# A change to a kernel

A Trainium2 kernel in raw Bass. Each change is traced through the code before it is run; then its result is given, and at the end why.

## The inputs

From the reference program:

~~~python
D_MODEL = 1024
BATCH = 1
SEQ = 512
DEPTH = 2
N_EVEN = (DEPTH + 1) // 2
N_ODD = DEPTH // 2
MEM_LEN = 256
NORM_EPS = 1e-6
MLA_HEADS = 8
MLA_NOPE = 64
MLA_ROPE = 32
MLA_QK = MLA_NOPE + MLA_ROPE
MLA_V = 64
MLA_Q_RANK = 384
MLA_KV_RANK = 256
ROPE_BASE = 10000.0
Q_BLOCK = 128
RW_HEADS = 8
RW_HEAD = 64
RW_DIM = RW_HEADS * RW_HEAD
RW_DECAY_LORA = 64
RW_AAA_LORA = 64
RW_GATE_LORA = 128
RW_LN_EPS = 64e-5
MLA_IN = MLA_Q_RANK + MLA_KV_RANK + MLA_ROPE
RW_IN = 3 * RW_DIM + RW_DECAY_LORA + RW_AAA_LORA + RW_GATE_LORA
EVEN_IN = MLA_IN + RW_IN
EVEN_MIX = MLA_HEADS * MLA_V + RW_DIM
SSM_INNER = 2 * D_MODEL
SSM_HEAD = 64
SSM_HEADS = SSM_INNER // SSM_HEAD
SSM_GROUPS = 4
SSM_STATE = 128
SSM_CONV = 4
SSM_CHUNK = 256
SSM_CONV_DIM = SSM_INNER + 2 * SSM_GROUPS * SSM_STATE
ODD_IN = SSM_INNER + SSM_CONV_DIM + SSM_HEADS
X_HEADS = 4
X_HEAD = 128
X_DIM = X_HEADS * X_HEAD
FFN_HIDDEN = -((-8 * D_MODEL) // (3 * 256)) * 256
CHUNK = 64
HEAD_DIM = 64
H_SPARSE = 8
def setup_inputs(seed=0):
    out = dict(first_inputs(seed))
    for name, value in second_inputs(seed + 1).items():
        if name != "x":
            out[name + "_2"] = value
    return out
def setup_inputs(seed=0):
    import zlib
    import numpy as np
    out = dict(_drawn_inputs(seed))
    spreads = {}
    factors = {'mla_q_norm': 6.497,
     'mla_kv_norm': 4.877,
     'mla_q_hnorm': 6.539,
     'mla_k_hnorm': 7.034,
     'rw_a0': 2.773,
     'rw_ln_b': 4.328,
     'ssm_conv_b': 2.854,
     'xa_norm_x': 6.011,
     'xa_norm_mem': 4.43,
     'xa_q_hnorm': 6.008,
     'xa_k_hnorm': 6.376,
     'mod_b_2': 4.435,
     'norm1_g_2': 7.006,
     'norm2_g_2': 5.481,
     'forget_bias_2': 2.905,
     'conv_b_2': 8.0,
     'final_g_2': 2.729}
    for name, (base, spread) in spreads.items():
        noise = np.random.default_rng([zlib.crc32(name.encode()), seed]).standard_normal(out[name].shape)
        drawn = base * np.exp(spread * noise) if base else spread * noise
        out[name] = jnp.asarray(drawn.astype(out[name].dtype))
    for name, factor in factors.items():
        out[name] = (out[name] * factor).astype(out[name].dtype)
    return out
~~~

## The kernel

This version passes the check below. Parts that the changes do not touch are left out, as marked.

~~~python
from contextlib import ExitStack
import numpy as np
import concourse.bass as bass
from concourse import mybir
F32 = mybir.dt.float32
F32R = mybir.dt.float32r
I32 = mybir.dt.int32
ALU = mybir.AluOpType
ACT = mybir.ActivationFunctionType
AX = mybir.AxisListType.X
ds = bass.ds
P = 128
S = 512
ST = S // P
D = 1024
DT = D // P
EPS = 1e-6
NEG = -1e30
MEM = 256
MT = MEM // P
H_MLA, NOPE, ROPE, V_MLA = 8, 64, 32, 64
QK = NOPE + ROPE
Q_RANK, KV_RANK = 384, 256
RW = 512
RT = RW // P
CH = 64
# ... lines 27 to 33 left out
HD = 64
N_TOK = 2768
# ... lines 36 to 39 left out
A_X, A_H, A_RING = 0, 4096, 8192
A_CONST = A_RING + 2 * SLOT
A_WORK = A_CONST + 5760
A_END = 53150
SLICE = 512
# ... lines 45 to 50 stand in the diff
        self.view = W.rearrange("(t p) n -> p t n", p=P)
        self.widths, self.tokens = list(widths), tokens
        self.parts = []
        at = col0
        for width in self.widths:
            if pair:
                self.parts.append([(0, at, width // 2), (width // 2, at + pair, width // 2)])
# ... lines 58 to 63 left out
    def tiles(self, c):
        return self.tokens or -(-self.widths[c] // P)
class Unit:
    def __init__(self, job, c, t0, n, slot):
        self.job, self.c, self.t0, self.n, self.slot = job, c, t0, n, slot
class Link:
    def __init__(self, eng, sem):
        self.eng, self.sem, self.base, self.n = eng, sem, 0, 0
# ... lines 72 to 79 left out
class K:
    def __init__(self, nc, ctx, dram):
        self.nc, self.dram = nc, dram
        kept = nc.sbuf_base
        self.A = ctx.enter_context(nc.sbuf_tensor("kept", [P, A_WORK], F32))
        work = nc.sbuf_base
# ... lines 86 to 88 left out
        self.W = ctx.enter_context(nc.sbuf_tensor("work", [P, A_END - A_WORK], F32))
        assert nc.sbuf_base == work + 4 * (A_END - A_WORK)
        self.PS = ctx.enter_context(nc.psum_tensor("banks", [P, 8, 512], F32))
# ... lines 92 to 95 left out
        self.X = self.view(A_X, 8, 512)
# ... lines 97 to 121 left out
    def const(self, *dims):
        off = self.const_at
        self.const_at += int(np.prod(dims))
        assert self.const_at <= A_WORK, self.const_at
        return self.view(off, *dims)
# ... lines 127 to 156 left out
    def keep_busy(self, pe, bank, n):
        for _ in range(n):
            pe.matmul(self.PS[:, bank, 0:P], self.ident, self.ones, start=True, stop=True)
# ... lines 160 to 167 left out
        self.free = list(k.pools[k.parity])
# ... lines 169 to 178 left out
    def signals(self, n):
        out, self.free = self.free[:n], self.free[n:]
        return out if n > 1 else out[0]
class Opened:
    N = 2
    def __init__(self, k, job, halves_at):
        self.k, self.job = k, job
        self.halves = k.split_view(halves_at, SLOTS, 2, SLICE)
    def signals(self, st):
        self.rounded = st.signals(1)
# ... lines 189 to 193 left out
    def scalar(self, act):
        for s in range(self.N):
# ... lines 196 to 198 left out
            act.activation(self.weights(s, 0), self.source(s), ACT.Copy).then_inc(self.rounded, 1)
# ... lines 200 to 204 left out
class Stream:
# ... lines 206 to 210 left out
        self.slices, self.chunks, tiles = [], [], 0
        for job, finish, hi, lo in jobs:
# ... lines 213 to 218 left out
        first = jobs[0][0].slice0
        for job, finish, _hi, _lo in jobs:
# ... lines 221 to 224 left out
        return next(q for q, chunk in enumerate(self.chunks) if chunk[0] is job)
    def bank(self, q, j):
        job, c = self.chunks[q][:2]
        if job.tokens:
            return self.k.PS[:, q % 2 * 4 + j, 0:job.widths[c]]
        return self.k.PS[0:min(P, job.widths[c] - j * P), q % 2 * 4 + j, :]
    def await_tile(self, eng, q, j):
        eng.wait_ge(self.tile_done, self.chunks[q][3] + j + 1)
    def await_slice(self, eng, s):
        q, job, c, t = self.slices[s][:4]
        if t == job.KT - 1:
            self.await_tile(eng, q, job.tiles(c) - 1)
# ... lines 237 to 239 left out
        job, c = self.slices[s][1:3]
        return self.halves[:, s % SLOTS, half, 0:job.widths[c]]
    def source(self, s):
        job, c, t = self.slices[s][1:4]
        u = job.unit_of[c, t]
        return self.k.unit_view(u)[:, t - u.t0, :]
    def tensor(self, pe):
# ... lines 247 to 249 left out
        k.keep_busy(pe, 7, self.idle_first)
        for s, (q, job, c, t, finish, hi, lo) in enumerate(self.slices):
            if s >= self.opened:
                pe.wait_ge(self.rounded, s - self.opened + 1)
            finish.ready(pe, c, t)
            if t == 0 and q >= 2:
# ... lines 256 to 274 stand in the diff
                finish.tensor_end(pe)
            else:
                finish.tensor(pe, c, t)
        for part in self.closing:
            part.tensor(pe)
    def round_slice(self, act, s):
        q, job, c, t = self.slices[s][:4]
# ... lines 282 to 286 left out
        act.activation(self.weights(s, 0), self.source(s), ACT.Copy).then_inc(self.rounded, 1)
# ... lines 288 to 291 left out
    def walk(self, ahead, side, rate, beside=iter(())):
        pending = []
# ... lines 294 to 296 left out
        for part in self.opening:
            work = side(part, None, None)
            for later in work:
                if later:
                    pending.append(work)
                    break
        for s, (q, job, c, t, finish, _hi, _lo) in enumerate(self.slices):
            if c == 0 and t == finish.flush:
                for work in pending:
# ... lines 306 to 314 stand in the diff
                try:
                    next(pending[0])
                    left -= 1
                except StopIteration:
                    pending.pop(0)
            next(beside, None)
        for work in (*pending, beside, *(side(part, None, None) for part in self.closing)):
# ... lines 322 to 324 left out
        for _job, finish, _hi, _lo in self.jobs:
# ... lines 326 to 332 left out
    def run(self):
        k = self.k
        with k.stage() as st:
# ... lines 336 to 360 left out
            @st.block.vector
            def _(dve):
                self.vector(dve)
            for part in parts:
# ... lines 365 to 370 stand in the diff
        self.freed = st.signals(1)
    def ready(self, pe, c, t):
        if self.after and c == 0:
            self.after.await_high(pe, t)
# ... lines 375 to 390 left out
    def __init__(self, dst, after=None, flush=None, side=None, beside=None):
        self.dst, self.after, self.flush, self.side, self.beside = dst, after, flush, side, beside
    def signals(self, st):
        self.freed = st.signals(1)
        if self.side:
            self.side.signals(st)
# ... lines 397 to 413 left out
class Halves:
    def __init__(self, T, src, hi, lo, after=None):
        self.T, self.src, self.hi, self.lo, self.after = T, src, hi, lo, after
    def signals(self, st):
        self.rounded, self.halved = st.signals(2)
    def tensor(self, pe):
        pass
    def scalar(self, act, q, c):
        for t in range(self.T):
            act.activation(self.hi(t), self.src(t), ACT.Copy).then_inc(self.rounded, 1)
            yield
    def vector(self, dve, link, q, c):
        for t in range(self.T):
            dve.wait_ge(self.rounded, t + 1)
            dve.tensor_tensor(self.lo(t), self.src(t), self.hi(t), ALU.subtract).then_inc(self.halved, 1)
# ... lines 429 to 435 left out
class Rms:
    def __init__(self, k, T, src, gain, halves, squares_at, n_squares, rows_at, tmp, n_tmp, dim, shift=None):
        self.k, self.T, self.src, self.gain, self.shift, self.turn = k, T, src, gain, shift, 0
        self.split = halves is not None
        if self.split:
            self.hi, self.lo = halves
        self.dim, self.tmp, self.n_tmp = dim, tmp, n_tmp
# ... lines 443 to 454 stand in the diff
         self.halved, self.folded) = (norm.squared, norm.summed, norm.averaged, norm.rooted, norm.inverted, norm.spread,
                                      norm.scaled, norm.rounded, norm.halved, norm.folded)
    def tiles(self, t):
        return self.turn * self.T + t
    def square_at(self, t):
        if not self.n_folded:
            return self.sq[:, t % self.n_squares, :]
        return self.sq[:, 1 + (t - 1) % (self.n_squares - 1) if t else 0, :]
    def square(self, act, t):
        if self.n_folded:
            if t >= self.n_squares:
                act.wait_ge(self.folded, t - self.n_squares + 1)
# ... lines 467 to 472 stand in the diff
            dve.wait_ge(self.folded, self.turn * (self.n_folded - 1) + t - 1)
        total = self.square_at(0)
        dve.tensor_tensor(total, total, self.square_at(t), ALU.add).then_inc(self.folded, 1)
    def sum(self, pe, t, bank):
        pe.wait_ge(self.squared, self.tiles(t + 1))
        self.add_up(pe, t, bank, t == 0, t == self.T - 1)
    def sum_folded(self, pe, bank):
        pe.wait_ge(self.folded, (self.turn + 1) * (self.n_folded - 1))
        self.add_up(pe, 0, bank, True, self.n_folded == self.T)
    def add_up(self, pe, t, bank, first, last):
        self.bank = bank
        squares = self.square_at(t)
        for i in range(ST):
            m = pe.matmul(bank[:, i * P:(i + 1) * P], squares[:, i * P:(i + 1) * P], self.k.ones,
                          start=first and i == 0, stop=last and i == ST - 1)
        m.then_inc(self.summed, 1)
    def spread_roots(self, pe, bank):
# ... lines 490 to 502 stand in the diff
            ins = act.activation(self.hi(t), src, ACT.Copy)
        else:
            ins = act.activation(self.hi(t), src, ACT.Identity, bias=self.shift(t))
        ins.then_inc(self.rounded, 1)
    def rest(self, dve, t):
        dve.wait_ge(self.rounded, self.tiles(t + 1))
        src = self.tmp(t % self.n_tmp)
# ... lines 510 to 515 left out
    def finish_scalar(self, act, steps=1):
        self.root_of(act)
        for _ in range(steps):
            yield
        for t in range(self.T if self.split else 0):
            self.round(act, t)
            yield
    def roots(self, dve, link):
        dve.wait_ge(self.summed, (self.turn + 1) * self.n_sums)
        sums = self.bank.rearrange("p (t n) -> p t n", n=P)[:, :, 0]
        dve.tensor_scalar(self.mean, sums, 1.0 / self.dim, EPS, ALU.mult, ALU.add).then_inc(self.averaged, 1)
        dve.wait_ge(self.rooted, self.turn + 1)
        inverse_root(dve, link, self.mean, self.root, self.t, self.inverted)
# ... lines 529 to 541 stand in the diff
                self.rest(dve, t - 1)
            yield
    def await_high(self, eng, t):
        eng.wait_ge(self.rounded, self.tiles(t + 1))
    def await_half(self, eng, t):
        eng.wait_ge(self.halved, self.tiles(t + 1))
class RowsLater(Rms):
# ... lines 549 to 555 left out
    def finish_scalar(self, act, steps=1):
        for t in range(self.T):
            self.round(act, t)
            yield
    def finish_vector(self, dve, link):
        for t in range(self.T + 1):
            if t < self.T:
                if t >= self.n_tmp:
                    dve.wait_ge(self.halved, t - self.n_tmp + 1)
                dve.tensor_scalar(self.tmp(t % self.n_tmp), self.src(t), self.gain(t), None, ALU.mult).then_inc(self.scaled, 1)
# ... lines 566 to 568 left out
        dve.wait_ge(self.summed, 1)
# ... lines 570 to 573 left out
class NormRest:
    def __init__(self, rms):
        self.rms = rms
    def signals(self, st):
        self.rms.signals(st)
# ... lines 579 to 584 left out
    def vector(self, dve, link, q, c):
        yield from self.rms.scale(dve)
    def more(self, block):
        pass
class AddToX(Finish):
    RIDES = 6
    FOLDED = 6
    def __init__(self, k, rms=None, gate=None, after=None, flush=None, ahead=None, rider=None, rms_later=False):
# ... lines 593 to 598 stand in the diff
        self.added = st.signals(1)
        if self.rms:
# ... lines 601 to 608 stand in the diff
            self.rider.await_added(eng, self.RIDES)
    def sums_bank(self):
        assert self.job.tiles(1) < 4
        return self.k.PS[:, (self.stream.first_chunk(self.job) + 1) % 2 * 4 + 3, :]
    def tensor(self, pe, c, t):
        if self.ahead and c == 0 and t == 5:
            self.ahead.multiply(pe, len(self.ahead.job.widths) - 1)
        if self.rider and c == 1 and t == self.job.KT - 3:
            self.rider.multiply(pe, self.RIDES, self.k.PS[:, self.stream.first_chunk(self.job) % 2 * 4, :])
    def tensor_end(self, pe):
        if self.rms_later:
            self.rms.sums_bank = self.sums_bank()
        elif self.rms:
            q2 = self.stream.first_chunk(self.job) + 2
# ... lines 623 to 635 stand in the diff
                self.rms.square(act, self.first(c) + j)
# ... lines 637 to 654 stand in the diff
                self.rms.fold(dve, t)
                yield
        if self.rider and c == 0:
            yield from self.rider.vector(dve, link, self.RIDES, self.k.PS[:, q % 2 * 4, :])
        if self.rms and c == len(self.job.widths) - 1:
            yield from self.rms.finish_vector(dve, link)
class Rider:
    STEPS = DT + 3
    HALF = DT // 2
    def __init__(self, k, l, slot_at, sum_at):
        cc, bc = k.cols["c_2"], k.cols[f"mod_b_2{l}"]
        self.k, self.out, self.bias, self.x = k, k.mod[l], k.par[:, bc:bc + 48], k.par[:, cc:cc + DT]
        self.slot, self.sum = k.view(slot_at, DT, 512), k.view(sum_at, 512)
        self.W = k.dram["mod_w_2"][l].rearrange("(t p) n -> p t n", p=P)
    def signals(self, st):
        self.first_loaded, self.second_loaded, self.first_used, self.summed, self.made, self.added = st.signals(6)
    def load(self, act, i, half):
        rows = slice(half * self.HALF, (half + 1) * self.HALF)
        act.dma_start(self.slot[:, rows, :], self.W[:, rows, i * 512:(i + 1) * 512]).then_inc(
            self.second_loaded if half else self.first_loaded, 16)
    def scalar(self, act, i, last):
        for n in range(self.STEPS):
# ... lines 677 to 679 left out
            if n == DT and not last:
                act.wait_ge(self.summed, i + 1)
                self.load(act, i + 1, 1)
            yield
    def vector(self, dve, link, i, bank):
        for t in range(DT):
# ... lines 686 to 698 left out
            else:
                ins.then_inc(self.summed, 1)
# ... lines 701 to 706 left out
        dve.tensor_tensor(out, out, self.bias[:, 4 * i:4 * i + 4], ALU.add).then_inc(self.added, 1)
        yield
    def multiply(self, pe, i, bank):
        pe.wait_ge(self.summed, i + 1)
# ... lines 711 to 713 left out
    def await_added(self, eng, i):
        eng.wait_ge(self.added, i + 1)
# ... lines 716 to 722 left out
    def first(self, c):
        return sum(self.job.tiles(i) for i in range(c))
# ... lines 725 to 744 left out
class Forget:
    LOW = 32
    def __init__(self, k, T, l, at, rows_at, pick_at):
        self.k, self.T, self.bias = k, T, k.bc[f"forget_bias{l}"].unsqueeze(1).to_broadcast([P, ST, 8])
        self.a, self.b = k.view(at, ST, 8), k.view(at + 32, ST, 8)
        self.sums = k.view(at + 64, ST, P)
        self.rows, self.pick = k.split_view(rows_at, S), k.split_view(pick_at, 8)
    def signals(self, st):
        self.step, self.ready, self.bent, self.summed, self.staged, self.turned, self.rounded, self.done = st.signals(8)
# ... lines 754 to 785 left out
        for first in (0, self.LOW):
# ... lines 787 to 789 left out
    def turn(self, pe, bank):
# ... lines 791 to 806 left out
        self.q, self.k, self.v, self.mask, self.keys, self.forget, self.number = q, k, v, mask, keys, forget, number
class Attend:
    opens = None
    QB, KB, SB, TB, OB = 2, 3, (6, 7), (0, 1), (4, 5)
    def __init__(self, k, heads, scale, work_at, hi, lo, dk, dv, key_tiles, ready, masked=False, idle_first=0):
        self.idle_first = idle_first
        self.k, self.heads, self.scale, self.hi, self.lo, self.ready = k, heads, scale, hi, lo, ready
# ... lines 814 to 822 left out
    def signals(self, st):
        (self.q_turned, self.q_ready, self.k_turned, self.k_ready, self.scored, self.peaked, self.exped, self.p_turned,
         self.p_taken, self.mixed, self.out_done, self.o_turned, self.o_rounded, self.o_ready, self.step) = st.signals(15)
        if self.opens:
            self.opens.signals(st)
# ... lines 828 to 838 left out
    def bank(self, n):
        return self.k.PS[:, n, :]
# ... lines 841 to 943 left out
    def exps(self, act, u):
# ... lines 945 to 948 left out
        src = self.sm[u % 2] if self.masked else self.bank(self.SB[u % 2])
# ... lines 950 to 1043 left out
class PairedHeads:
    QB, KB, SB, TB, OB = 2, 3, (6, 7), (0, 1), (4, 5)
# ... lines 1046 to 1048 left out
    def __init__(self, k, heads, scale, q_tiles, k_tiles, score_tiles, mixed_tiles, out, few_at, hi, lo, dk, ready, idle_first=0):
        self.k, self.heads, self.scale, self.hi, self.lo, self.ready, self.dk = k, heads, scale, hi, lo, ready, dk
# ... lines 1051 to 1055 left out
    def signals(self, st):
        (self.q_turned, self.q_ready, self.k_turned, self.k_ready, self.scored, self.peaked, self.exped, self.inverted,
         self.inv_spread, self.inv_turned, self.inv_taken, self.p_turned, self.p_taken, self.p_moved, self.mixed, self.o_made, self.o_rounded,
         self.o_ready) = st.signals(18)
# ... lines 1060 to 1080 left out
    def bank(self, n):
        return self.k.PS[:, n, :]
# ... lines 1083 to 1199 left out
        act.activation(tile, tile, ACT.Exp, bias=self.top[:, u % 8:u % 8 + 1], scale=-1.0,
                       accum_out=self.total[:, u % 16:u % 16 + 1]).then_inc(self.exped, 1)
# ... lines 1202 to 1310 left out
    def signals(self, st):
        super().signals(st)
        self.k_rounded, self.q_halved, self.q_staged, self.k_staged = st.signals(4)
# ... lines 1314 to 1373 left out
        bank, q = self.bank(self.SB[u % 2])[:, 0:n], self.q_tile(h)[:, t * P:(t + 1) * P]
# ... lines 1375 to 1412 left out
    def __init__(self, k, hid_hi, hid_lo, sg_at, rider, rider0, after=None, flush=None):
        self.k, self.hi, self.lo, self.after, self.flush = k, hid_hi, hid_lo, after, flush
        self.sg = k.view(sg_at, 4, S)
        self.rider, self.rider0 = rider, rider0
    def signals(self, st):
        self.bent, self.gated, self.made, self.rounded, self.halved = st.signals(5)
        if self.rider0 == 0:
            self.rider.signals(st)
# ... lines 1421 to 1468 left out
    def __init__(self, k, l, tile0, hid_hi, hid_lo, cv_at, sg_at, after=None, flush=None):
        self.k, self.l, self.tile0, self.hi, self.lo, self.after, self.flush = k, l, tile0, hid_hi, hid_lo, after, flush
        self.cv, self.sg = k.view(cv_at, 4, S), k.view(sg_at, 2, S)
    def signals(self, st):
        self.begun, self.tapped, self.bent, self.made, self.rounded, self.halved = st.signals(6)
# ... lines 1474 to 1531 left out
class Mixed(Finish):
    def __init__(self, k, xbc, sg_at, after=None, flush=None, tile0=0, before=None):
        self.tile0, self.before = tile0, before
        self.k, self.xbc, self.sg, self.after, self.flush = k, xbc, k.view(sg_at, 4, S), after, flush
    def signals(self, st):
        self.begun, self.tapped, self.made = st.signals(3)
    def tensor_end(self, pe):
        if self.tile0:
            last = len(self.job.widths) - 1
# ... lines 1541 to 1551 left out
        for _ in range(6):
# ... lines 1553 to 1579 left out
    def __init__(self, k, y, sg_at, norms, after=None, flush=None):
        self.k, self.y, self.sg, self.norms, self.after, self.flush = k, y, k.view(sg_at, 4, S), norms, after, flush
    def signals(self, st):
        self.gated, self.made = st.signals(2)
        self.norms[0].signals(st)
        for turn, norm in enumerate(self.norms):
            norm.fold_first(norm.T)
            norm.follow(self.norms[0], turn)
# ... lines 1588 to 1619 left out
        for _ in range(self.rate * (self.SUM - 2)):
# ... lines 1621 to 1635 left out
    def __init__(self, G, after=None, flush=None):
        self.G, self.after, self.flush = G, after, flush
    def signals(self, st):
        self.gated = st.signals(1)
# ... lines 1640 to 1649 left out
    def __init__(self, G, first, hi, lo, after=None, flush=None):
        self.G, self.first, self.hi, self.lo, self.after, self.flush = G, first, hi, lo, after, flush
    def signals(self, st):
        self.gated, self.made, self.rounded, self.halved = st.signals(4)
# ... lines 1654 to 1690 left out
def inverse_root(dve, link, v, r, t, done=None):
    link(dve.reciprocal(r, r))
    refine_root(dve, link, v, r, t, done)
def refine_root(dve, link, v, r, t, done=None):
    link(dve.scalar_tensor_tensor(out=t, in0=v, scalar=-0.5, in1=r, op0=ALU.mult, op1=ALU.mult))
    link(dve.tensor_tensor(t, t, r, ALU.mult))
    ins = dve.scalar_tensor_tensor(out=r, in0=t, scalar=1.5, in1=r, op0=ALU.add, op1=ALU.mult)
    if done is None:
        link(ins)
    else:
        ins.then_inc(done, 1)
def norm(k, src, T, group, dst, sq, n_sq, ones, dim, eps=EPS, width=S, gain=None, shift=None, r=None, eps_op=ALU.add):
    assert shift is None
    nc, PS = k.nc, k.PS
# ... lines 1705 to 1707 left out
    with k.stage() as st:
        squared, summed, mean_ready, root_ready, sq_free, step, rr, done = st.signals(8)
        block = st.block
        def root(act, g):
            act.wait_ge(mean_ready, g + 1)
            act.activation(r(g % 2), mean(g % 2), ACT.Sqrt).then_inc(root_ready, 1)
        def apply(dve, link, g):
            dve.wait_ge(root_ready, g + 1)
            inverse_root(dve, link, mean(g % 2), r(g % 2), r(2)[:, 0:width])
            for t in range(g * group, (g + 1) * group):
# ... lines 1718 to 1724 left out
                ins.then_inc(done, 1)
        @block.scalar
        def _(act):
            for t in range(T):
                if t >= n_sq:
                    act.wait_ge(sq_free, t - n_sq + 1)
                act.activation(sq(t % n_sq), src(t), ACT.Square).then_inc(squared, 1)
# ... lines 1732 to 1744 left out
        def _(dve):
            link = Link(dve, step)
            for g in range(G):
                dve.wait_ge(sq_free, (g + 1) * group)
                if g >= 2:
                    dve.wait_ge(done, (g - 1) * group)
# ... lines 1751 to 1754 left out
def setup(k):
    nc, dram, PS = k.nc, k.dram, k.PS
    k.ident, k.ones = k.const(P), k.const(P)
# ... lines 1758 to 1761 left out
    rows = []
# ... lines 1763 to 1793 left out
    HALF = [ROPE // 2, 8]
    k.cos = [k.const(ST, h) for h in HALF]
    k.sin = [k.const(ST, h) for h in HALF]
    k.const_at += -k.const_at % 8
    k.memT_at = k.const_at
    k.memT = k.const(DT, MEM)
# ... lines 1800 to 1805 stand in the diff
    mem_in = k.view(at_tile(46), MT, D)
    at = A_WORK + n_tiles * P + ST * D
    pos_i = [k.view(at + ST * i, ST) for i in range(2)]
    freq = [k.view(at + 8, ROPE // 2), k.view(at + 8 + ROPE // 2, 8)]
    ang, turn, red = ([k.view(at + 64 + (2 * i + n) * ST * (ROPE // 2), ST * (ROPE // 2)) for n in range(2)]
                      for i in range(3))
    ROWS, N_DMA = [], 0
    with k.stage() as st:
        (rows_in, x_ready, small_in, shapes, base_ready, turned, taken, step, sin_ready, ang_ready, rows_zero,
         picked, placed, mem_ready) = st.signals(14)
        rms = norm_even(k, None, DT)
# ... lines 1817 to 1819 left out
        for name, ap, n in rows:
            done = 0
            while done < n:
                m = min(n - done, P - at_row % P)
                ROWS.append((at_row // P, at_row % P, m, ap[done:done + m, :]))
                at_row, done = at_row + m, done + m
        @block.sync
        def _(sp):
# ... lines 1828 to 1834 left out
            for dst, name in ((k.dt_bias, "ssm_dt_bias"), (k.a_neg, "ssm_a_log")):
                sp.dma_start(dst[0:SSM_H, :], dram[name][0].rearrange("(p a) -> p a", a=1)).then_inc(small_in, 16)
# ... lines 1837 to 1840 left out
        def _(act):
# ... lines 1842 to 1847 left out
            for n in range(2):
# ... lines 1849 to 1851 left out
                act.activation(k.cos[n].rearrange("p t h -> p (t h)"), turn[n][:, 0:m], ACT.Sin).then_inc(sin_ready, 1)
# ... lines 1853 to 1859 left out
        def _(pool):
            step_n = 0
            def fill(dst, value):
                nonlocal step_n
                step_n += 1
                pool.memset(dst, value).then_inc(base_ready, 1)
# ... lines 1866 to 1882 left out
            for dst, base, sign in ((k.below, -1, 1), (k.above, -1, -1), (k.upto, 0, -1)):
                pool.wait_ge(base_ready, step_n)
                step_n += 1
                pool.tensor_copy(dst, k.blocks).then_inc(base_ready, 1)
# ... lines 1887 to 1892 left out
        def _(pe):
# ... lines 1894 to 1905 left out
            for t in range(n_tiles):
                pe.wait_ge(taken, n - 3)
                pe.transpose(PS[:, n % 4, 0:P], staging[:, t, :], k.ident).then_inc(turned, 1)
# ... lines 1909 to 2007 left out
        self.k, self.places, self.half = k, list(places), None
# ... lines 2009 to 2015 left out
        at, self.half = self.half + S // 2, None
# ... lines 2017 to 2020 left out
        self.k, self.l, self.hi, self.lo = k, l, hi, lo
        self.idle = self.IDLE + later
        self.tmp = k.view(at, 3, MEM)
    def signals(self, st):
        self.scaled, self.rounded, self.halved = st.signals(3)
# ... lines 2026 to 2028 left out
        for _ in range(self.idle):
# ... lines 2030 to 2035 left out
        for _ in range(self.idle):
# ... lines 2037 to 2060 left out
    def signals(self, st):
        self.averaged, self.rooted, self.normed = st.signals(3)
# ... lines 2063 to 2091 left out
    def signals(self, st):
        self.summed, self.rooted = st.signals(2)
# ... lines 2094 to 2115 left out
class CrossAttend(Attend):
# ... lines 2117 to 2121 left out
    def signals(self, st):
        super().signals(st)
        self.low = st.signals(1)
# ... lines 2125 to 2127 left out
    def root(self, u):
# ... lines 2129 to 2214 left out
HALVES_AT = A_WORK + 25472
HID_AT = A_WORK + 8 * S
SG_AT = A_WORK + 17280
SCRATCH_AT = SG_AT + 4 * S
# ... lines 2219 to 2268 left out
def even(k, plan):
# ... lines 2270 to 2282 left out
    squares = k.view(W(46), ST, H_MLA * QK)
# ... lines 2284 to 2292 left out
    def ready(pe):
# ... lines 2294 to 2296 left out
    tiles = [k.view(W(n), S) for n in range(46, 60)]
# ... lines 2298 to 2308 left out
    tiles = k.view(W(0), 34, S)
# ... lines 2310 to 2320 left out
    def signals(self, st):
        self.freed, self.rope_taken, self.rope_turned, self.rope_ready = st.signals(4)
        self.q_norm.signals(st)
        self.kv_norm.signals(st)
# ... lines 2325 to 2381 left out
    def signals(self, st):
        self.squared = st.signals(1)
# ... lines 2384 to 2404 left out
    def signals(self, st):
        self.taken, self.squared = st.signals(2)
# ... lines 2407 to 2425 left out
class MemNorm:
# ... lines 2427 to 2435 left out
    def signals(self, st):
        self.turned, self.squared, self.summed, self.averaged, self.rooted, self.laid, self.spread, self.scaled = st.signals(8)
    def pair(self, i):
# ... lines 2439 to 2457 left out
    def spread_roots(self, pe):
        rows = self.k.PS[:, 6, MEM:2 * MEM]
        for m in range(MT):
            pe.wait_ge(self.laid, m + 1)
            ins = pe.matmul(rows[:, m * P:(m + 1) * P], self.k.ones, self.diagonal[:, m, :], start=True, stop=True)
        ins.then_inc(self.spread, 1)
# ... lines 2464 to 2478 left out
    def vector(self, dve, link):
# ... lines 2480 to 2491 left out
        rows = k.PS[:, 6, MEM:2 * MEM].unsqueeze(1).to_broadcast([P, 2, MEM])
# ... lines 2493 to 2497 left out
class HeadPrep:
# ... lines 2499 to 2507 left out
    def signals(self, st):
        self.memory.signals(st)
        self.rope_spread, self.reduced, self.averaged, self.logged, self.rooted, self.normed = st.signals(6)
# ... lines 2511 to 2534 left out
    def vector(self, dve, link, _q, _c):
# ... lines 2536 to 2544 left out
        for n in range(2):
            v, mean, root = self.heads[n], self.mean[:, n, :], self.root[:, n, :]
# ... lines 2547 to 2581 left out
    def signals(self, st):
        self.begun, self.shifted = st.signals(2)
    def first(self, c):
        return sum(len(tiles) for tiles in self.tiles[:c])
# ... lines 2586 to 2614 left out
class RwkvPrep:
# ... lines 2616 to 2620 left out
        def signals(self, st):
            pass
# ... lines 2623 to 2640 left out
    def signals(self, st):
        (self.loaded, self.squared, self.summed, self.averaged, self.logged, self.rooted, self.refined, self.made, self.taken,
         self.scanned, self.less, self.mixed, self.used, self.spread, self.placed, self.bonus_made, self.bonus_summed,
         self.bonus_taken, self.first_e, self.second_e, self.third_e, self.g_made) = st.signals(22)
# ... lines 2645 to 2695 left out
    def scalar(self, act, q, c):
        k, PS = self.k, self.k.PS
        for n in range(2 * RT):
            t = n % RT
            act.wait_ge(self.made, n + 1)
            dst, bias = (self.lw, "rw_w0") if n < RT else (self.a, "rw_a0")
# ... lines 2702 to 2711 left out
        for t in range(RT):
            if t >= 2:
                act.wait_ge(self.used, t - 1)
            act.activation(self.mixes[t % 2], self.a[:, t, :], ACT.Identity, scale=col(k, "rw_k_a", t),
                           bias=k.ka_kept[:, t:t + 1]).then_inc(self.mixed, 1)
# ... lines 2717 to 2811 left out
    def signals(self, st):
        (self.summed, self.centered, self.squared, self.var_summed, self.averaged, self.logged, self.rooted, self.refined,
         self.bonus_spread, self.bonus_used, self.spread, self.ready, self.rounded, self.halved) = st.signals(14)
# ... lines 2815 to 2818 left out
    def bank(self, t):
        return self.k.PS[:, (5, 6, 7, 4)[t], :]
# ... lines 2821 to 2896 left out
def recurrence(k, ka, kb, kk, kr, kv, lam, y, places, both):
    nc, PS = k.nc, k.PS
    NP = RT
# ... lines 2900 to 2904 left out
    INVERSE = [k.view(places[2 * x], NP, 3 * CH) for x in range(2)]
    assert places[1] == places[0] + S and places[3] == places[2] + S
    take = Places(k, places[4:])
    A = [[take(NP, CH) for _ in range(2)] for _ in range(2)]
    KT, BR, KR, BTOK, KTOK, V = ([take(NP, CH) for _ in range(2)] for _ in range(6))
# ... lines 2910 to 2954 left out
    with k.stage() as st:
# ... lines 2956 to 2959 left out
        def _(pe):
            order = []
# ... lines 2962 to 2989 left out
            def tokens(src, c, x):
# ... lines 2991 to 3007 left out
            def extend(c, n, x):
                lhs, pair = of(A[x][n % 2]), INVERSE[x]
# ... lines 3010 to 3099 left out
        def _(act):
            order = []
            def bank(i, columns=FIRST):
                return PS[:, i, :].rearrange("p (q n) -> p q n", n=P)[:, :, columns]
# ... lines 3104 to 3112 left out
            def tokens(c, x):
# ... lines 3114 to 3132 left out
        def _(dve):
            order = []
# ... lines 3135 to 3139 left out
            def bank(i, columns=FIRST):
                return PS[:, i, :].rearrange("p (q n) -> p q n", n=P)[:, :, columns]
# ... lines 3142 to 3229 left out
class Steps(Finish):
# ... lines 3231 to 3234 left out
    def signals(self, st):
        self.freed, self.begun, self.bent = st.signals(3)
# ... lines 3237 to 3244 left out
    def vector(self, dve, link, q, c):
# ... lines 3246 to 3263 left out
        mask, parts, ident, picks = self.spread_with
# ... lines 3265 to 3302 left out
def state_space(k):
    nc, PS = k.nc, k.PS
    W = at_tile
    HG, NH, PAIRS = SSM_H // GROUPS, SSM_H, SSM_H // 2
# ... lines 3307 to 3319 left out
    mask, parts, ident, picks = odd_spread(k)
# ... lines 3321 to 3325 left out
    with k.stage() as st:
# ... lines 3327 to 3331 left out
        order, count = [], {}
# ... lines 3333 to 3365 left out
        def _(pe):
            def aux(kind, g, c, n, i):
# ... lines 3368 to 3385 left out
                elif kind == "SP":
                    pe.wait_ge(laid, 1)
                    pe.wait_ge(paired, g + 1)
                    pair = pairs[g % 2][:, 2 * c:2 * c + 2, :].rearrange("p h d -> p (h d)")
# ... lines 3390 to 3401 left out
            def mix(q):
# ... lines 3403 to 3406 left out
                for t in range(ST):
                    for n in (2 * q, 2 * q + 1):
                        half, at = slice(n % 2 * 64, n % 2 * 64 + 64), n % HG * 64
# ... lines 3410 to 3433 left out
        def _(act):
# ... lines 3435 to 3467 left out
            def lay_pairs(g):
                if g >= 2:
                    act.wait_ge(sinced, 4 * (g - 1))
                ones = picks[:, g * HG:(g + 1) * HG].unsqueeze(2).to_broadcast([P, HG, 64])
# ... lines 3472 to 3488 left out
        def _(pool):
            for g in range(GROUPS):
# ... lines 3491 to 3498 left out
                for c in range(2):
                    pool.wait_ge(stated, 3 * g + c + 1)
                    dst = faded if c == 0 else mid
# ... lines 3502 to 3624 left out
    def signals(self, st):
        pass
# ... lines 3627 to 3694 left out
    def signals(self, st):
        self.doubled, self.turned, self.k_up, self.q_up, self.scored, self.bent, self.added, self.ready = st.signals(8)
    def more(self, block):
        pass
    def bank(self, n):
        return self.k.PS[:, self.BANK[n % len(self.BANK)], :]
# ... lines 3701 to 3776 left out
    def signals(self, st):
        pass
# ... lines 3779 to 3791 left out
    def signals(self, st):
        pass
# ... lines 3794 to 3843 left out
    def signals(self, st):
        self.turned, self.taken, self.stored = st.signals(3)
# ... lines 3846 to 3851 left out
    def bank(self, f):
        return self.k.PS[:, (self.add.stream.first_chunk(self.add.job) + 1) % 2 * 4 + f % 3, :]
# ... lines 3854 to 3887 left out
~~~

## The check

Each version is built for the chip and then run in the instruction-level simulator with its race detector on. The run must end, and the outputs must be finite and agree with the reference within bounds. A version can fail by a data race, a semaphore race, a deadlock, NaN or inf, wrong values, a read of memory that it has not written, or a refusal by the build. The simulator fills memory that was never written with NaN and refuses most reads of bytes that still belong to an earlier tile.

## Change 1, to the kernel above

~~~diff
--- before.py
+++ after.py
@@ -45,6 +45,7 @@
 UNIT = 2048
 UNITS = 4
 SLOTS = 4
+HALF_TOKENS = slice(0, S // 2), slice(S // 2, S)
 class Job:
     def __init__(self, W, widths, col0=0, pair=0, tokens=0, parts=None):
         self.KT = W.shape[0] // P
@@ -256,19 +257,23 @@
                 self.chunks[q - 2][2].await_free(pe, self.chunks[q - 2][1])
             whi, wlo = self.weights(s, 0), self.weights(s, 1)
             n = job.tiles(c)
-            for i, (w, a) in enumerate(((whi, hi(t)), (wlo, hi(t)), (whi, lo(t)))):
-                if i == 1:
+            terms = (whi, hi(t)), (wlo, hi(t)), (whi, lo(t))
+            order = [(i, j) for i in range(3) for j in range(n)]
+            if t == job.KT - 1 and finish.rushes(c):
+                order.sort(key=lambda pair: pair[1])
+            for i, j in order:
+                if (i, j) == (1, 0):
                     pe.wait_ge(k.slices_split, self.jobs[0][0].slice0 + s + 1)
-                elif i == 2:
+                elif (i, j) == (2, 0):
                     finish.ready_low(pe, c, t)
-                for j in range(n):
-                    if job.tokens:
-                        lhs, rhs = a[:, j * P:(j + 1) * P], w
-                    else:
-                        lhs, rhs = w[:, j * P:min((j + 1) * P, job.widths[c])], a
-                    m = pe.matmul(self.bank(q, j), lhs, rhs, start=t == 0 and i == 0, stop=t == job.KT - 1 and i == 2)
-                    if t == job.KT - 1 and i == 2:
-                        m.then_inc(self.tile_done, 1)
+                w, a = terms[i]
+                if job.tokens:
+                    lhs, rhs = a[:, j * P:(j + 1) * P], w
+                else:
+                    lhs, rhs = w[:, j * P:min((j + 1) * P, job.widths[c])], a
+                m = pe.matmul(self.bank(q, j), lhs, rhs, start=t == 0 and i == 0, stop=t == job.KT - 1 and i == 2)
+                if t == job.KT - 1 and i == 2:
+                    m.then_inc(self.tile_done, 1)
             if t < job.KT - 1:
                 m.then_inc(self.slice_done, 1)
             if s + 1 == len(self.slices) or self.slices[s + 1][1] is not job:
@@ -306,9 +311,17 @@
                     for _ in work:
                         pass
                 pending = []
+            rushed = t == job.KT - 1 and finish.rushes(c)
+            if rushed:
+                for work in pending:
+                    for _ in work:
+                        pass
+                pending = [side(finish, q, c)]
+                for _ in range(job.tiles(c)):
+                    next(pending[0])
             if s + SLOTS < n:
                 ahead(s + SLOTS)
-            if t == job.KT - 1:
+            if t == job.KT - 1 and not rushed:
                 pending.append(side(finish, q, c))
             left = rate(finish)
             while left and pending:
@@ -365,6 +378,8 @@
                 part.more(st.block)
 class Finish:
     flush, rate, after = None, 2, None
+    def rushes(self, c):
+        return False
     def of(self, stream, job):
         self.stream, self.job = stream, job
     def signals(self, st):
@@ -443,12 +458,14 @@
         self.sq, self.n_squares = k.view(squares_at, n_squares, S), n_squares
         small = k.view(rows_at, 3, ST)
         self.mean, self.root, self.t = small[:, 0, :], small[:, 1, :], small[:, 2, :]
-        self.n_folded, self.n_sums = 0, T
+        self.n_folded, self.n_sums, self.by_halves = 0, T, False
     def fold_first(self, n):
         self.n_folded, self.n_sums = n, self.T - n + 1
     def signals(self, st):
         (self.squared, self.summed, self.averaged, self.rooted, self.inverted, self.spread, self.scaled, self.rounded,
          self.halved, self.folded) = st.signals(10)
+        if self.by_halves:
+            self.half_squared, self.half_spread, self.half_scaled = st.signals(3)
     def follow(self, norm, turn):
         self.turn = turn
         (self.squared, self.summed, self.averaged, self.rooted, self.inverted, self.spread, self.scaled, self.rounded,
@@ -467,6 +484,18 @@
         elif t >= self.n_squares:
             act.wait_ge(self.summed, self.tiles(t - self.n_squares + 1))
         act.activation(self.square_at(t), self.src(t), ACT.Square).then_inc(self.squared, 1)
+    def square_half(self, act, t, half, number):
+        if number == 0 and t >= self.n_squares:
+            act.wait_ge(self.folded, t - self.n_squares + 1)
+        act.activation(self.square_at(t)[:, half], self.src(t)[:, half], ACT.Square).then_inc(self.half_squared, 1)
+    def sum_halves(self, pe, t, bank):
+        squares, last = self.square_at(t), t == self.T - 1
+        for i in range(ST):
+            if i % 2 == 0:
+                pe.wait_ge(self.half_squared, 2 * (t - self.n_folded) + i // 2 + 1)
+            m = pe.matmul(bank[:, i * P:(i + 1) * P], squares[:, i * P:(i + 1) * P], self.k.ones, start=False,
+                          stop=last and i == ST - 1)
+        m.then_inc(self.summed, 1)
     def fold(self, dve, t):
         dve.wait_ge(self.squared, self.tiles(t + 1))
         if t >= 2:
@@ -490,13 +519,26 @@
         self.rows = bank
         pe.wait_ge(self.inverted, self.turn + 1)
         for i in range(ST):
-            m = pe.matmul(bank[:, i * P:(i + 1) * P], self.root[:, i:i + 1].to_broadcast([P, P]), self.k.ident, start=True,
-                          stop=True)
+            m = pe.transpose(bank[:, i * P:(i + 1) * P], self.root[:, i:i + 1].to_broadcast([P, P]), self.k.ident)
+            if self.by_halves and i == 1:
+                m.then_inc(self.half_spread, 1)
         m.then_inc(self.spread, 1)
     def root_of(self, act):
         act.wait_ge(self.averaged, self.turn + 1)
         act.activation(self.root, self.mean, ACT.Sqrt).then_inc(self.rooted, 1)
+    def round_halves(self, act):
+        for half, done in zip(HALF_TOKENS, (self.half_scaled, self.scaled)):
+            act.wait_ge(done, 1)
+            src, dst = self.tmp(0)[:, half], self.hi(0)[:, half]
+            if self.shift is None:
+                ins = act.activation(dst, src, ACT.Copy)
+            else:
+                ins = act.activation(dst, src, ACT.Identity, bias=self.shift(0))
+        ins.then_inc(self.rounded, 1)
     def round(self, act, t):
+        if self.by_halves and t == 0:
+            self.round_halves(act)
+            return
         act.wait_ge(self.scaled, self.tiles(t + 1))
         src = self.tmp(t % self.n_tmp)
         if self.shift is None:
@@ -529,13 +571,21 @@
     def finish_vector(self, dve, link):
         self.roots(dve, link)
         yield
-        dve.wait_ge(self.spread, self.turn + 1)
+        if not self.by_halves:
+            dve.wait_ge(self.spread, self.turn + 1)
         yield from self.scale(dve)
     def scale(self, dve):
         for t in range(self.T + 1):
             if t < self.T:
                 if self.split and t >= self.n_tmp:
                     dve.wait_ge(self.halved, self.tiles(t - self.n_tmp + 1))
+                if self.by_halves and t == 0:
+                    for half, ready, done in zip(HALF_TOKENS, (self.half_spread, self.spread), (self.half_scaled, self.scaled)):
+                        dve.wait_ge(ready, 1)
+                        dve.scalar_tensor_tensor(out=self.tmp(0)[:, half], in0=self.src(0)[:, half], scalar=self.gain(0),
+                                                 in1=self.rows[:, half], op0=ALU.mult, op1=ALU.mult).then_inc(done, 1)
+                    yield
+                    continue
                 dve.scalar_tensor_tensor(out=self.tmp(t % self.n_tmp), in0=self.src(t), scalar=self.gain(t), in1=self.rows,
                                          op0=ALU.mult, op1=ALU.mult).then_inc(self.scaled, 1)
             if t >= 1 and self.split:
@@ -593,6 +643,7 @@
         self.folded = rms.T if rms_later else self.FOLDED
         if rms:
             rms.fold_first(self.folded)
+            rms.by_halves = not rms_later
         self.k, self.rms, self.gate, self.after, self.flush, self.rms_later = k, rms, gate, after, flush, rms_later
         self.ahead, self.rider = ahead, rider
     def signals(self, st):
@@ -601,8 +652,10 @@
             self.rms.signals(st)
     def first(self, c):
         return sum(self.job.tiles(i) for i in range(c))
+    def rushes(self, c):
+        return self.rms is not None and not self.rms_later and c == len(self.job.widths) - 1
     def await_free(self, eng, c):
-        eng.wait_ge(self.added, self.first(c + 1))
+        eng.wait_ge(self.added, self.first(c + 1) + (self.job.tiles(c) if self.rushes(c) else 0))
         if self.rms and not self.rms_later and c == len(self.job.widths) - 1:
             eng.wait_ge(self.rms.scaled, self.rms.T)
         if self.rider and c == 0:
@@ -623,13 +676,20 @@
             free = q2 % 2 * 4 + 2
             assert self.job.tiles(2) <= 2
             self.rms.sum_folded(pe, self.sums_bank())
-            self.k.keep_busy(pe, free, 2)
             for t in range(self.folded, self.rms.T):
-                self.rms.sum(pe, t, self.sums_bank())
+                self.rms.sum_halves(pe, t, self.sums_bank())
             self.k.keep_busy(pe, free, 6)
             self.rms.spread_roots(pe, self.k.PS[:, q2 % 2 * 4 + 3, :])
-            self.k.keep_busy(pe, free, 8)
+            self.k.keep_busy(pe, free, 5)
     def scalar(self, act, q, c):
+        if self.rushes(c):
+            for j in range(self.job.tiles(c)):
+                for h, half in enumerate(HALF_TOKENS):
+                    act.wait_ge(self.added, self.first(c) + 2 * j + h + 1)
+                    self.rms.square_half(act, self.first(c) + j, half, h)
+                yield
+            yield from self.rms.finish_scalar(act)
+            return
         for j in range(self.job.tiles(c)):
             if self.rms:
                 act.wait_ge(self.added, self.first(c) + j + 1)
@@ -637,18 +697,22 @@
             yield
         if self.rider and c == 0:
             yield from self.rider.scalar(act, self.RIDES, False)
-        if self.rms and c == len(self.job.widths) - 1:
+        if self.rms and self.rms_later and c == len(self.job.widths) - 1:
             yield from self.rms.finish_scalar(act)
+        if self.rms and not self.rms_later and c == len(self.job.widths) - 2:
+            act.activation(self.k.idle, self.k.ones[:, 0:1], ACT.Sqrt)
+            yield
     def vector(self, dve, link, q, c):
         for j in range(self.job.tiles(c)):
             self.stream.await_tile(dve, q, j)
-            x, bank = self.k.X[:, self.first(c) + j, :], self.stream.bank(q, j)
-            if self.gate is None:
-                ins = dve.tensor_tensor(x, bank, x, ALU.add)
-            else:
-                ins = dve.scalar_tensor_tensor(out=x, in0=bank, scalar=self.gate(self.first(c) + j), in1=x, op0=ALU.mult,
-                                               op1=ALU.add)
-            ins.then_inc(self.added, 1)
+            for half in HALF_TOKENS if self.rushes(c) else (slice(0, S),):
+                x, bank = self.k.X[:, self.first(c) + j, half], self.stream.bank(q, j)[:, half]
+                if self.gate is None:
+                    ins = dve.tensor_tensor(x, bank, x, ALU.add)
+                else:
+                    ins = dve.scalar_tensor_tensor(out=x, in0=bank, scalar=self.gate(self.first(c) + j), in1=x, op0=ALU.mult,
+                                                   op1=ALU.add)
+                ins.then_inc(self.added, 1)
             yield
         if self.rms:
             for t in range(max(self.first(c), 1), min(self.first(c + 1), self.folded)):
@@ -1800,6 +1864,7 @@
     k.mod, k.gain1, k.gain2 = ([k.const(n) for _ in range(2)] for n in (48, DT, DT))
     k.pick, k.spread = k.const(ROW), k.const(P)
     k.mu_kept, k.ka_kept = k.const(14), k.const(RT)
+    k.idle = k.const(1)
     picks = k.view(at_tile(50), P)
     staging = k.view(A_WORK, n_tiles, P)
     x_in = k.view(A_WORK + n_tiles * P, ST, D)
~~~

### Trace

1. The hunks in order.
 - `HALF_TOKENS`: two slices, columns 0:256 and 256:512.
 - `Stream.tensor`: the three product loops become one `order` list, sorted by `j` on the last slice of a rushed chunk. It touches the chunk's banks, `slices_split` and `tile_done`.
 - `walk`: at a rushed last slice, pending work is drained, then the chunk's own side work takes `tiles(c)` steps before `ahead`.
 - `Finish.rushes`: False by default.
 - `Rms`: `by_halves`, and the semaphores `half_squared`, `half_spread`, `half_scaled`.
 - `square_half`, `sum_halves`: half-tile squares, and their sums in the sums bank.
 - `spread_roots`: `transpose` replaces `matmul`, with an increment after `i == 1`. `round_halves`, `finish_vector` and `scale` split tile 0 by halves.
 - `AddToX`: `rushes`, `await_free`, `tensor_end`, `scalar` and `vector`. The last chunk's adds go by halves, and a `Sqrt` goes to `k.idle`.
 - `setup`: `k.idle = k.const(1)`.

2. Product order. With n=2 the normal list is (0,0),(0,1),(1,0),(1,1),(2,0),(2,1). The stable sort gives (0,0),(1,0),(2,0),(0,1),(1,1),(2,1). Does a low-half read precede its wait? `(i, j) == (1, 0)` waits for `slices_split` before any `i == 1`, and `(2, 0)` calls `ready_low` before any `i == 2`. The last `m` is (2,1) in both lists. Tile 0's bank receives its last product before tile 1's group resumes in another bank, and `tile_done` still rises in tile order. This closes.

3. Chunk shape. `FOLDED = 6`, `assert self.job.tiles(1) < 4`, `assert self.job.tiles(2) <= 2` and eight tiles fit tiles 4, 2, 2. So `first(2)` is 6 and the rushed chunk is c=2 with tiles 6 and 7.

4. Count of `added`. Chunks 0 and 1 give 6. Chunk 2 gives two halves for each of two tiles, total 10. ACT waits `first(c) + 2 * j + h + 1`: 7, 8, 9, 10. `await_free` for c=2 waits 8 + 2 = 10; for c=0 it waits 4 and for c=1 it waits 6. The counts agree.

5. Squares and sums. `squared` now reaches 6. The only printed waits on it for this case are in `fold`, with t up to 5, so at most 6. `half_squared` reaches 4. In `sum_halves`, t=6 waits 1 then 2, and t=7 waits 3 then 4. `square_half` keeps the slot wait on `folded` at its first half, which covers the second half on the same ACT queue. `summed` rises once in `sum_folded` and twice here, 3 in all; `n_sums` is 8 - 6 + 1 = 3. `self.bank` is set by `add_up` inside `sum_folded`. The group opens with a start at its first matmul only, and later ones use `start=False`, so no bit of the sum is cleared. This closes.

6. Does draining in `walk` make a cycle? At the last slice s of chunk 2, work of chunks 0 and 1 is drained on ACT and DVE. It needs PE only through chunk 1, which precedes this slice in PE order. The two early steps need `tile_done` of slice s. Slice s was prepared by `ahead(s)` four slices before, since the call is `ahead(s + SLOTS)` with `SLOTS = 4`. PE then waits in `tensor_end` for squares that ACT issues in those same steps, and for roots that DVE and ACT issue afterwards. The products of slices after s are not needed by these waits. The vector and scalar generators each yield once per tile, so two `next` calls do not exhaust them. No cycle appears.

7. Does a subclass miss the half increments? `RowsLater.finish_scalar` calls `round`, and its vector side never increments `half_scaled`. Its `dve.wait_ge(self.summed, 1)` matches `n_sums` = 1, which is `folded = rms.T`, the `rms_later` case. There `rms.by_halves = not rms_later` is False. `NormRest` likewise runs with `by_halves` False. This closes.

8. Tile 0 scaling. Half 0 increments `half_scaled` and half 1 increments `scaled`; tiles 1 to 7 add seven, so `scaled` reaches 8 as `await_free` expects. `round_halves` waits for each, then increments `rounded` once, after the second ACTIVATE. The Trainium skill gives ScalarE a strict FIFO queue (PSUM page), though it does not spell out completion of the earlier one there; both writes precede the increment in that queue. The `continue` skips the full-width scaling of tile 0, and no `t >= 1` work is lost.

9. The transposed spread. The input is `root[:, i:i+1]` broadcast to 128 by 128 and the output is fp32, the same dtype. The Trainium skill's TensorE page gives a transpose as `in.T @ identity`, which is what the old matmul computed. Clearing bits between disjoint columns does not erase data. The values are right.

10. Who touches the rows bank between `half_spread` and `spread`? PE issues:
 - i=0: columns 0:128
 - i=1: columns 128:256, `m.then_inc(self.half_spread, 1)`
 - i=2: columns 256:384
 - i=3: columns 384:512, `m.then_inc(self.spread, 1)`

 All are in `self.k.PS[:, q2 % 2 * 4 + 3, :]`, a single 2 KiB bank on all 128 partitions. DVE runs `dve.wait_ge(ready, 1)` with `ready` = `half_spread`, then `scalar_tensor_tensor(... in1=self.rows[:, half] ...)` on columns 0:256 of that bank. Is i=2 or i=3 ordered before or after this read? PE has no wait between i=1 and i=3, and DVE's wait is met at i=1. The old `dve.wait_ge(self.spread, self.turn + 1)` that ordered the first read behind i=3 is now under `if not self.by_halves`.

11. Do disjoint columns save it? The Trainium skill's PSUM page says that a TensorE write and a VectorE read of the same bank and quadrant at once raise a collision even on disjoint columns, and that PSUM must be guarded by bank, not by address. Both accesses span all four quadrants. Two 128-column transposes follow the increment directly while a 256-column read begins, so overlap is the expected timing. The half-bank design permits exactly this conflict.

12. Do the other half accesses share the fault? DVE's half adds read the bank of tile 0 after its `tile_done`, while PE works in tile 1's bank. `keep_busy` uses bank `free`, offset 2, neither 0 nor 1 nor 3. The sums bank is read only after `summed` is 3. These are clean.

13. Remaining places. `k.idle` is one word written only by ACT and never read; `k.ones` is filled in setup. The constant total and the size of the semaphore pools are left out, so neither is settled; growth is one word and three semaphores per norm.

14. Weighing. The counts, the products and the drain order hold. The fault is the first-half read of the spread rows by DVE, with PE still writing columns 256:512 of the same bank and no semaphore between them. It comes at the first `AddToX` with a norm that is not `rms_later`. Values by address would stay right, so the forecast is a PSUM bank conflict; the residual doubt is whether the detector charges disjoint columns of one bank.

Verdict before the run: it fails with a data race (chance of passing: 39 in 100).

### Result

The version failed with a data race.

~~~text
PsumBankConflict: PSUM bank conflict (core 0): DVE READ(banks) and the earlier PE WRITE(banks) both use PSUM bank 3, partitions 0-31, and nothing orders them: the earlier instruction is PE instruction #3341 and engine DVE is only synchronized with PE instructions through #3339.
Prior Instruction I-7263 :  PE Matmult out=[dt.float32@banks_set+1920:[[4096, 128], [1, 128]]] in=[dt.float32@kept_set+16384:[[22144, 128], [1, 128]], dt.float32@work_set+10247:[[31006, 128], [0, 128]]] start_tensor_calc=True stop_tensor_calc=True is_transpose=True tile_size=(128, 128) tile_position=(0, 0)  update:S[stage1_signal10]++1
Current Instruction I-11437 : DVE TensorScalarPtr wait:S[stage1_signal16]>=1 out=[dt.float32@work_set+11776:[[31006, 128], [1, 256]]] in=[dt.float32@kept_set:[[22144, 128], [1, 256]], dt.float32@kept_set+18199:[[22144, 128], [1, 1]], dt.float32@banks_set+1536:[[4096, 128], [1, 256]]] op0=AluOpType.mult reverse0=False op1=AluOpType.mult reverse1=False apply_transpose=False is_tensor_scalar_addr=False is_scalar_tensor_tensor=True is_tensor_tensor_scan=False negate_second_output=False  update:S[stage1_signal17]++1
~~~

## Trying a fix

Step 10 found it: the DVE read at `banks_set+1536` waits `stage1_signal16`, reaching PE #3339 (`i == 1`), while PE #3341 writes 1920 in bank 3. The early `half_spread` wait is the fault; waiting for `spread` orders every write without another bank's lifetime.

~~~diff
--- before.py
+++ after.py
@@ -466,5 +466,5 @@
          self.halved, self.folded) = st.signals(10)
         if self.by_halves:
-            self.half_squared, self.half_spread, self.half_scaled = st.signals(3)
+            self.half_squared, self.half_scaled = st.signals(2)
     def follow(self, norm, turn):
         self.turn = turn
@@ -521,6 +521,4 @@
         for i in range(ST):
             m = pe.transpose(bank[:, i * P:(i + 1) * P], self.root[:, i:i + 1].to_broadcast([P, P]), self.k.ident)
-            if self.by_halves and i == 1:
-                m.then_inc(self.half_spread, 1)
         m.then_inc(self.spread, 1)
     def root_of(self, act):
@@ -572,6 +570,5 @@
         self.roots(dve, link)
         yield
-        if not self.by_halves:
-            dve.wait_ge(self.spread, self.turn + 1)
+        dve.wait_ge(self.spread, self.turn + 1)
         yield from self.scale(dve)
     def scale(self, dve):
@@ -581,6 +578,5 @@
                     dve.wait_ge(self.halved, self.tiles(t - self.n_tmp + 1))
                 if self.by_halves and t == 0:
-                    for half, ready, done in zip(HALF_TOKENS, (self.half_spread, self.spread), (self.half_scaled, self.scaled)):
-                        dve.wait_ge(ready, 1)
+                    for half, done in zip(HALF_TOKENS, (self.half_scaled, self.scaled)):
                         dve.scalar_tensor_tensor(out=self.tmp(0)[:, half], in0=self.src(0)[:, half], scalar=self.gain(0),
                                                  in1=self.rows[:, half], op0=ALU.mult, op1=ALU.mult).then_inc(done, 1)
~~~

DVE now passes `spread`, raised by the last transpose, before either half read, and the following `keep_busy` writes bank `free`. The half adds, squares, sums, scales and rounds remain, and one semaphore fewer is taken. `half_scaled` still reaches 1 and `scaled` 8. No new cycle arises, because the transposes need only `inverted`. What remains is a fault later in the run that the conflict hid, such as one in the drained work of `walk`. Chance of passing: 87 in 100.

The patched version passed the check.

The run confirms that ordering both half reads behind `spread` removes the conflict and that it hid no later fault that the check finds; the patched version was not run on a chip. The patch cures the fault. It gives up one part of the change: the overlap of the first half's scaling with transposes `i=2` and `i=3`. The half adds, squares, sums and rounds stay. The printed code shows no other place to mend.

## Why change 1 failed

The deciding rule is the one that step 11 gives: two engines on one bank and quadrant at once collide even at disjoint columns. Before the change, `dve.wait_ge(self.spread, self.turn + 1)` kept DVE out of the rows bank until all four writes were done. By the page that step 11 names, a chip that overlaps them raises `PSUM_COLLISION` and may return wrong reads. This was not run on a chip.

The trace in hindsight. The forecast was right. Steps 10 and 11 decided it.

Step 13 is false in "three semaphores per norm": `if self.by_halves` gives three only to norms that set it, and none to the `rms_later` ones.

Step 3's tile split 4, 2, 2 is a guess from the asserts and `FOLDED`, since the widths are not printed. Step 13's "`k.ones` is filled in setup" and step 7's "`NormRest` likewise runs with `by_halves` False" rest on left-out lines.

The result settles step 14's doubt: the detector does charge disjoint columns of one bank. The patched version keeps `k.idle`, and takes two half semaphores where the change took three. Its pass settles the space doubt of step 13 for the check, and the pool doubt for two.

To carry over. When a change splits one PSUM handoff into halves with an earlier semaphore, check that the producer's remaining writes go to another bank or to other quadrants than the half already released, or are ordered with its read by a semaphore. Disjoint columns of one bank and quadrant are not enough.
